# A change to a kernel

A Trainium2 kernel in raw Bass. Each change is traced through the code before it is run; then its result is given, and at the end why.

## The inputs

From the reference program:

~~~python
D_MODEL = 1024
BATCH = 1
SEQ = 1024
DEPTH = 1
DEC_BATCH = 8
DEC_SEQ = 1
PAST_LEN = 8192
PAGE_SIZE = 128
CONV_DIM = D_MODEL // 2
CONV_W = 3
SGU_DIM = D_MODEL - CONV_DIM
SGU_GROUPS = 4
SGU_GROUP_DIM = SGU_DIM // SGU_GROUPS
CHUNK = 128
IN_DIM = 3 * CONV_DIM + 2 * SGU_DIM
PEER_HEADS = 8
N_KEYS = 128
N_EXPERTS = N_KEYS * N_KEYS
PEER_TOPK = 16
D_QUERY = 256
D_HALF = D_QUERY // 2
TOKEN_BLOCK = 128
EPS = 1e-6
kernel_name = 'hybrid_conv_sgu_peer_decode_step'
_drawn_inputs = setup_inputs
def setup_inputs(seed: int = 0) -> dict:
    key = jax.random.key(seed)
    ks = jax.random.split(key, 24)
    def nrm(k, shape, scale):
        return jax.random.normal(k, shape, jnp.float32) * scale
    return {
        'x_prompt': nrm(ks[0], (BATCH, SEQ, D_MODEL), 1.0),
        'x_sample': nrm(ks[1], (DEC_BATCH, DEC_SEQ, D_MODEL), 1.0),
        'state_conv': nrm(ks[2], (DEPTH, DEC_BATCH, CONV_W - 1, CONV_DIM), 1.0),
        'c_prompt': nrm(ks[3], (BATCH, D_MODEL), 1.0),
        'c_sample': nrm(ks[4], (DEC_BATCH, D_MODEL), 1.0),
        'w_ada': nrm(ks[5], (DEPTH, D_MODEL, 6 * D_MODEL), 0.5 * D_MODEL ** -0.5),
        'b_ada': nrm(ks[6], (DEPTH, 6 * D_MODEL), 0.01),
        'g_pre_mix': 1.0 + nrm(ks[7], (DEPTH, D_MODEL), 0.05),
        'w_in': nrm(ks[8], (DEPTH, D_MODEL, IN_DIM), D_MODEL ** -0.5),
        'conv_w': nrm(ks[9], (DEPTH, CONV_DIM, CONV_W), CONV_W ** -0.5),
        'sgu_norm_g': 1.0 + nrm(ks[10], (DEPTH, SGU_DIM), 0.05),
        'w_s': nrm(ks[11], (DEPTH, SGU_GROUPS, CHUNK, CHUNK), CHUNK ** -0.5),
        'b_s': 1.0 + nrm(ks[12], (DEPTH, SGU_GROUPS, CHUNK), 0.1),
        'w_out': nrm(ks[13], (DEPTH, D_MODEL, D_MODEL), D_MODEL ** -0.5),
        'g_post_mix': 1.0 + nrm(ks[14], (DEPTH, D_MODEL), 0.05),
        'g_pre_ffn': 1.0 + nrm(ks[15], (DEPTH, D_MODEL), 0.05),
        'w_q': nrm(ks[16], (DEPTH, D_MODEL, PEER_HEADS * D_QUERY), D_MODEL ** -0.5),
        'sub_keys': nrm(ks[17], (DEPTH, PEER_HEADS, 2, N_KEYS, D_HALF), D_HALF ** -0.5),
        'expert_u': nrm(ks[18], (DEPTH, N_EXPERTS, D_MODEL), D_MODEL ** -0.5),
        'expert_v': nrm(ks[19], (DEPTH, N_EXPERTS, D_MODEL), D_MODEL ** -0.5),
        'g_post_ffn': 1.0 + nrm(ks[20], (DEPTH, D_MODEL), 0.05),
    }
def setup_inputs(seed=0):
    import zlib
    import numpy as np
    out = dict(_drawn_inputs(seed))
    spreads = {}
    factors = {'g_post_ffn': 4.083}
    for name, (base, spread) in spreads.items():
        noise = np.random.default_rng([zlib.crc32(name.encode()), seed]).standard_normal(out[name].shape)
        drawn = base * np.exp(spread * noise) if base else spread * noise
        out[name] = __import__('jax').numpy.asarray(drawn.astype(out[name].dtype))
    for name, factor in factors.items():
        out[name] = (out[name] * factor).astype(out[name].dtype)
    return out
~~~

## The kernel

This version passes the check below. Parts that the changes do not touch are left out, as marked.

~~~python
import numpy as np
from contextlib import ExitStack
import concourse.bass as bass
from concourse import mybir
F32 = mybir.dt.float32
BF16 = mybir.dt.bfloat16
U32 = mybir.dt.uint32
ALU = mybir.AluOpType
ACT = mybir.ActivationFunctionType
AX = mybir.AxisListType.X
ds = bass.ds
P = 128
D = 1024
KD = D // P
SEQ = 1024
NS = 8
# ... lines 17 to 20 left out
HEADS = 8
KEYS = 128
TOPK = 16
QCOLS = 2 * KEYS
HALF = 512
# ... lines 26 to 29 left out
SHIFT1, SCALE1, GATE1, SHIFT2, SCALE2, GATE2 = range(6)
class Steps:
    def __init__(self, eng, sem, base=0):
        self.eng, self.sem, self.base, self.n = eng, sem, base, 0
    def did(self, ins):
        ins.then_inc(self.sem, 1)
        self.n += 1
        return ins
    def settle(self, back=0):
        self.eng.wait_ge(self.sem, self.base + self.n - back)
def build(nc, t):
    scratch = {
        "mod": nc.dram_tensor("mod_rows", (9, 6, D), F32, kind="Internal").ap(),
        "x1": nc.dram_tensor("x1_rows", (NBLK * P, D), F32, kind="Internal").ap(),
        "h2": nc.dram_tensor("h2_rows", (NBLK * P, D), F32, kind="Internal").ap(),
    }
    with ExitStack() as ctx:
        ident = ctx.enter_context(nc.sbuf_tensor("ident", [P, P], F32))
        keysT = ctx.enter_context(nc.sbuf_tensor("keysT", [P, HEADS * 2, KEYS], F32))
        wide = ctx.enter_context(nc.sbuf_tensor("wide", [P, KD * IN_DIM], F32))
        w_in = wide[:, :].rearrange("p (k n) -> p k n", k=KD)
        w_q = wide[:, 0:KD * HEADS * QCOLS].rearrange("p (k n) -> p k n", k=KD)
# ... lines 52 to 58 left out
def condition(nc, t, scratch, ident, w_in, w_out, wsT, keysT):
    ROWS = NS + 1
    CHUNKS = 6 * D // HALF
    RING = 3
    QUADS = 4
    Q = P // QUADS
    PER = D // HALF
    with ExitStack() as ctx:
        def sb(name, shape, dt=F32):
            return ctx.enter_context(nc.sbuf_tensor(name, shape, dt))
        def sem(name):
            return ctx.enter_context(nc.semaphore(name))
# ... lines 71 to 76 left out
        mod = sb("mod", [P, CHUNKS, P])
# ... lines 78 to 84 left out
        x1 = sb("s_x1", [P, PER, P])
        h2 = h
        before = sb("s_before", [P, 2, P])
# ... lines 88 to 96 left out
        eps = sb("s_eps", [P, 1])
# ... lines 98 to 100 left out
        ps_wsT = ctx.enter_context(nc.psum_tensor("ps_wsT", [P, G, P], F32))
        ps_ada = [ctx.enter_context(nc.psum_tensor(f"ps_ada{r}", [P, P], F32)) for r in range(RING)]
        ps_p = ctx.enter_context(nc.psum_tensor("s_ps_p", [P, D], F32))
        ps_o = ctx.enter_context(nc.psum_tensor("s_ps_o", [P, PER, P], F32))
        ps_cT = ps_T[:, 0:KD * ROWS].rearrange("p (k r) -> p k r", r=ROWS)
        ps_sum = ps_T[:, HALF - 1:HALF]
        turned_rows = ps_T[:, 0:PER * P]
        ps_b, ps_c, ps_h, ps_u, ps_v = [ps_p[:, n * P:(n + 1) * P] for n in range(5)]
# ... lines 109 to 115 stand in the diff
        ws_landed = sem("ws_landed")
        keys_landed = sem("keys_landed")
        loaded = sem("s_loaded")
        win_landed = sem("win_landed")
        wout_landed = sem("wout_landed")
        ada_landed = [sem(f"ada_landed{r}") for r in range(RING)]
        silu_done = sem("silu_done")
        const_done = sem("const_done")
# ... lines 124 to 130 left out
        ada_done = [sem(f"ada_done{r}") for r in range(RING)]
        ada_added = [sem(f"ada_added{r}") for r in range(RING)]
# ... lines 133 to 150 left out
        def _(sp):
            sp.dma_start(c_rows[0:NS, :], t["c_sample"]).then_inc(c_landed, 16)
            sp.dma_start(c_rows[NS:ROWS, :], t["c_prompt"]).then_inc(c_landed, 16)
# ... lines 154 to 161 left out
            sp.wait_ge(const_done, CONSTS)
            sp.dma_start(scratch["h2"][SEQ:SEQ + P, :].rearrange("p (a c) -> p a c", c=P),
                         zero[:, :].rearrange("p (a c) -> p a c", a=1).to_broadcast([P, KD, P])).then_inc(zero_stored, 16)
# ... lines 165 to 180 left out
            for j in range(QUADS):
                sp.dma_start(sample_rows(scratch["x1"], j), x1[Q * j:Q * j + NS, :, :]).then_inc(stored, 16)
            sp.wait_ge(zero_stored, 16)
            sp.wait_ge(row_step, SAMPLE_H2)
            for j in range(QUADS):
                sp.dma_start(sample_rows(scratch["h2"], j), h2[Q * j:Q * j + NS, :, :]).then_inc(stored, 16)
# ... lines 187 to 276 left out
            def turn(rows):
                for n in range(PER):
                    last = pe.transpose(turned_rows[:, n * P:(n + 1) * P], rows[:, n, :], ident[:, :])
                last.then_inc(turned, 1)
# ... lines 281 to 403 left out
def mix_prompt(nc, t, scratch, ident, w_in, w_out, wsT, w_q):
    with ExitStack() as ctx:
        def sb(name, shape, dt=F32):
            return ctx.enter_context(nc.sbuf_tensor(name, shape, dt))
        def sem(name):
            return ctx.enter_context(nc.semaphore(name))
# ... lines 410 to 413 left out
        rows = [sb(f"rows{i}", [P, D]) for i in range(2)]
# ... lines 415 to 428 left out
        eps = sb("eps", [P, 1])
# ... lines 430 to 445 left out
        const_done = sem("mconst_done")
# ... lines 447 to 687 left out
        def _(pe):
# ... lines 689 to 693 left out
            def turn(h, b):
                pe.wait_ge(xn_done, 1 + 4 * h + b + 1)
                if h and b == 0:
                    pe.wait_ge(gated_done, 4 * h)
                    pe.wait_ge(mixed_kept, 1 + 4 * h)
                if b >= 2:
                    pe.wait_ge(hT_done, 4 * h + b - 1)
                for k in range(KD):
                    last = pe.transpose(ps_xT[b % 2][k // 4][:, k % 4 * P:(k % 4 + 1) * P],
                                        rows[b % 2][:, k * P:(k + 1) * P], ident[:, :])
                last.then_inc(xT_done, 1)
            def mixed(h, b):
                pe.wait_ge(vn_done, 1 + 4 * h + b + 1)
                pe.wait_ge(mixed_kept, 1 + 4 * h + b)
                for g in range(G):
                    pe.matmul(ps_mixed[:, g * P:(g + 1) * P], v_norm[:, g * P:(g + 1) * P], wsT[:, g, :],
                              start=True, stop=False)
                    last = pe.matmul(ps_mixed[:, g * P:(g + 1) * P], ones_row[:, :],
                                     bs_row[:, g * P:(g + 1) * P], start=False, stop=True)
                last.then_inc(mixed_done, 1)
            for b in range(TB):
                turn(0, b)
            for h in range(PASSES):
                for b in range(TB):
# ... lines 718 to 724 left out
                    for k in range(KD):
                        last = pe.matmul(ps_v[b % 2][:, :], hT[:, k, b * P:(b + 1) * P],
                                         w_in[:, k, 3 * CONV + CONV:IN_DIM], start=(k == 0), stop=(k == KD - 1))
                    last.then_inc(v_done, 1)
# ... lines 729 to 752 left out
                for b in range(TB):
# ... lines 754 to 758 left out
                    for n in range(2):
                        for k in range(KD):
                            last = pe.matmul(ps_o[b % 2][:, n * HALF:(n + 1) * HALF], yT[:, k, b * P:(b + 1) * P],
                                             w_out[:, k, n * HALF:(n + 1) * HALF], start=(k == 0), stop=(k == KD - 1))
                    last.then_inc(o_done, 1)
def peer(nc, t, scratch, ident, w_q, spare, keysT):
    RING = 8
    CAND = TOPK * TOPK
# ... lines 767 to 773 stand in the diff
        def sem(name):
            return ctx.enter_context(nc.semaphore(name))
        h2_in = sb("h2_in", [P, D])
        h2T = sb("h2T", [P, KD, P])
        u_rows = spare + [sb(f"u_rows{s}", [P, D]) for s in range(len(spare), RING)]
        v_rows = [sb(f"v_rows{s}", [P, D]) for s in range(RING)]
# ... lines 780 to 785 left out
        top_f = sb("top_f", [P, 2, TOPK])
        cand = sb("cand", [P, TOPK, TOPK])
        cand_less = sb("cand_less", [P, CAND])
        pair_v = sb("pair_v", [P, TOPK])
        pair_i = sb("pair_i", [P, TOPK], U32)
        pair_hl = sb("pair_hl", [P, 2, TOPK], U32)
        pair_f = sb("pair_f", [P, 2, TOPK])
        pick = sb("pick", [P, 2, TOPK, TOPK])
# ... lines 794 to 811 stand in the diff
        out_rows = sb("out_rows", [P, D])
        gate2_b = sb("gate2_b", [P, D])
        gate2_s = sb("gate2_s", [P, D])
        zeros = sb("zeros", [P, HALF], BF16)
        gain2 = v_rows[0]
        ps_x = ctx.enter_context(nc.psum_tensor("ps_x", [P, D], F32))
        ps_y = ctx.enter_context(nc.psum_tensor("ps_y", [P, D], F32))
# ... lines 819 to 831 stand in the diff
        xs_landed = sem("xs_landed")
        u_landed = [sem(f"u_landed{s}") for s in range(RING)]
        v_landed = [sem(f"v_landed{s}") for s in range(RING)]
        v_used = sem("v_used")
        const_done = sem("p_const_done")
        gate2_done = sem("gate2_done")
        h2_turned = sem("h2_turned")
        h2T_done = sem("h2T_done")
        x_kept = sem("x_kept")
        q_done = sem("q_done")
        q_copied = sem("q_copied")
        qT_done = sem("qT_done")
        qT_copied = sem("qT_copied")
        s_done = sem("s_done")
        s_copied = sem("s_copied")
        head_step = sem("head_step")
        soft_step = sem("soft_step")
        exp_done = sem("exp_done")
# ... lines 850 to 856 stand in the diff
        weight_turned = sem("weight_turned")
        spread_done = sem("spread_done")
        y_done = sem("y_done")
        y_ssq = sem("y_ssq")
        y_std = sem("y_std")
        y_inverse = sem("y_inverse")
        y_used = sem("y_used")
        out_done = sem("out_done")
        out_stored = sem("out_stored")
        block = ctx.enter_context(nc.Block())
        @block.sync
        def _(sp):
            def load_x1(b):
# ... lines 870 to 882 stand in the diff
                sp.wait_ge(h2_turned, 2 * b + 2)
                sp.wait_ge(x_kept, b + 1)
                sp.dma_start(h2_in[:, :], scratch["h2"][(b + 1) * P:(b + 2) * P, :]).then_inc(h2_landed, 16)
# ... lines 886 to 907 stand in the diff
                pool.indirect_dma_start(u_rows[g % RING][:, :], None, t["expert_u"][0],
                                        bass.IndirectOffsetOnAxis(ap=idx, axis=0)).then_inc(u_landed[g % RING], 16)
            def gather_v(g, idx):
                if g >= RING:
# ... lines 912 to 944 stand in the diff
                    act.wait_ge(h2_turned, 2 * blk + n + 1)
                    nc.scalar.activation(h2T[:, 4 * n:4 * n + 4, :], ps[:, :, :], ACT.Copy).then_inc(h2T_done, 1)
# ... lines 947 to 955 stand in the diff
                nc.scalar.activation(qT_sb[:, :], flat_b[:, 0:QCOLS], ACT.Copy).then_inc(qT_copied, 1)
                act.wait_ge(s_done, hd + 1)
                if hd:
# ... lines 959 to 1032 stand in the diff
                    own.settle(back=1)
                    own.did(dve.match_replace(s_less[:, p, :], top_v[:, p, 0:8], s_sb[:, p, :], LOWEST))
                for p in range(2):
                    own.did(dve.max_index(top_i[:, p, 0:8], top_v[:, p, 0:8], s_sb[:, p, :]))
                assert own.n == SEARCHED, own.n
                own.settle(back=2)
                for p in range(2):
                    own.did(dve.max(top_v[:, p, 8:16], s_less[:, p, :]))
# ... lines 1041 to 1048 left out
                flat = cand[:, :, :].rearrange("p a b -> p (a b)")
# ... lines 1050 to 1066 left out
                for p in range(2):
                    own.did(dve.tensor_tensor(
                        pick[:, p, :, :], count[:, :].rearrange("p (o r) -> p o r", o=1).to_broadcast([P, TOPK, TOPK]),
                        pair_f[:, p, :].rearrange("p (k o) -> p k o", o=1).to_broadcast([P, TOPK, TOPK]),
                        ALU.is_equal))
                for p in range(2):
                    own.settle(back=1)
                    own.did(dve.tensor_tensor(
                        pick[:, p, :, :], pick[:, p, :, :],
                        top_f[:, p:p + 1, :].to_broadcast([P, TOPK, TOPK]), ALU.mult))
                for p in range(2):
# ... lines 1078 to 1157 stand in the diff
                pe.wait_ge(h2_landed, 16 * blk + 16)
                for n, ps in enumerate((ps_a, ps_b)):
                    if blk:
                        pe.wait_ge(s_copied if n == 0 else qT_copied, HEADS * blk)
# ... lines 1162 to 1169 stand in the diff
                for k in range(KD):
# ... lines 1171 to 1248 stand in the diff
_OUTS = [("y_prompt", (1, SEQ, D)), ("y_sample", (NS, 1, D)), ("new_conv_prompt", (1, 1, 2, CONV)),
         ("new_conv_sample", (1, NS, 2, CONV)), ("sgu_v_sample", (1, NS, 1, CONV))]
def kernel(**inputs):
    import concourse.bacc as _bacc
# ... lines 1253 to 1264 left out
~~~

## The check

Each version is built for the chip and then run in the instruction-level simulator with its race detector on. The run must end, and the outputs must be finite and agree with the reference within bounds. A version can fail by a data race, a semaphore race, a deadlock, NaN or inf, wrong values, a read of memory that it has not written, or a refusal by the build. The simulator fills memory that was never written with NaN and refuses most reads of bytes that still belong to an earlier tile.

## Change 1, to the kernel above

~~~diff
--- before.py
+++ after.py
@@ -109,7 +109,7 @@
         def quad(ap, j):
             return ap.rearrange("r (n j c) -> r n j c", j=QUADS, c=P)[:, :, j, :]
         def sample_rows(ap, j):
-            return ap[SEQ:SEQ + P, :].rearrange("(a i) (n j c) -> a i n j c", i=32, j=QUADS, c=P)[:, 0:2, :, j, :]
+            return ap[SEQ:SEQ + NS, :].rearrange("r (n j c) -> r n j c", j=QUADS, c=P)[:, :, j, :]
         c_landed = sem("c_landed")
         b_landed = sem("b_landed")
         gains_landed = sem("gains_landed")
@@ -767,7 +767,11 @@
     CHAIN = 28
     SEARCHED = 6
     NB = SEQ // P
-    QUADS = P // 4
+    WIDE = 2 * TOPK
+    TILES = P // 4
+    QUADS = TILES // 4
+    ROUNDS = 4 * NB
+    KEPT = 4
     with ExitStack() as ctx:
         def sb(name, shape, dt=F32):
             return ctx.enter_context(nc.sbuf_tensor(name, shape, dt))
@@ -794,18 +798,24 @@
         pick_f = sb("pick_f", [P, 2, TOPK])
         count_i = sb("count_i", [P, TOPK], mybir.dt.int32)
         count = sb("count", [P, TOPK])
-        expert_f = sb("expert_f", [P, HEADS * TOPK])
-        best = sb("best", [P, HEADS, TOPK])
-        gate = sb("gate", [P, 2, HEADS, TOPK])
-        total = sb("total", [P, HEADS])
-        inverse = sb("inverse", [P, HEADS])
-        u_idx = [sb(f"u_idx{i}", [P, P], U32) for i in range(2)]
-        v_idx = [sb(f"v_idx{i}", [P, P], U32) for i in range(2)]
-        gateT = sb("gateT", [P, P])
-        dot = sb("dot", [P, 2, P])
-        act_u = sb("act_u", [P, P])
-        weight = sb("weight", [P, P])
-        spread = sb("spread", [P, 4 * 32 * 32])
+        expert_f = [sb(f"expert_f{i}", [P, 4, WIDE]) for i in range(2)]
+        best = sb("best", [P, 2, TOPK])
+        gate = [sb(f"gate{i}", [P, 2, TOPK]) for i in range(KEPT + 1)]
+        gate_four = [sb(f"gate_four{i}", [P, 4, WIDE]) for i in range(2)]
+        total = sb("total", [P, 2])
+        inverse = sb("inverse", [P, 2])
+        u_idx = [sb(f"u_idx{i}", [P, WIDE], U32) for i in range(KEPT)]
+        v_idx = [sb(f"v_idx{i}", [P, TILES], U32) for i in range(KEPT)]
+        s_idx = sb("s_idx", [P, 4, 2], U32)
+        gateT = sb("gateT", [P, 4, 2])
+        dot = sb("dot", [P, 2, WIDE])
+        act_u = sb("act_u", [P, WIDE])
+        weight = sb("weight", [P, 4, WIDE])
+        spread = [sb(f"spread{i}", [P, TILES * 32]) for i in range(2)]
+        dot_s = sb("dot_s", [P, 4, 2])
+        act_s = sb("act_s", [P, 4, 2])
+        weight_s = sb("weight_s", [P, 4, 2])
+        spread_s = sb("spread_s", [P, 4 * 2 * 32])
         y_stat = sb("y_stat", [P, 3])
         eps = sb("p_eps", [P, 1])
         x1_in = sb("x1_in", [P, D])
@@ -819,13 +829,24 @@
         ps_a = ctx.enter_context(nc.psum_tensor("ps_a", [P, 4, P], F32))
         ps_b = ctx.enter_context(nc.psum_tensor("ps_b2", [P, 4, P], F32))
         ps_w = ctx.enter_context(nc.psum_tensor("ps_w", [P, 4, P], F32))
+        ps_t = ctx.enter_context(nc.psum_tensor("ps_t", [P, 4, P], F32))
         flat_a = ps_a[:, :, :].rearrange("p a b -> p (a b)")
         flat_b = ps_b[:, :, :].rearrange("p a b -> p (a b)")
-        ps_weight, ps_expert, ps_gate = ps_w[:, 0, :], ps_w[:, 1, :], ps_w[:, 2, :]
-        def diagonal(n):
-            return spread[:, :].rearrange("p (j x) -> p j x", j=4)[:, :, 0:33 * (n - 1) + 1:33]
-        def sample_row(n):
-            return 32 * (n % 4) + n // 4
+        ps_weight, ps_expert, ps_gate = ps_t[:, 0, :], ps_w[:, 1, :], ps_w[:, 2, :]
+        def tile_at(i):
+            return QUADS * (i % 4) + i // 4
+        def diagonal(ap, groups, tiles, a):
+            rows = ap[32 * a:32 * a + 32, :].rearrange("p (g x) -> p g x", g=groups)
+            return rows[:, :, a:a + 36 * (tiles - 1) + 1:36]
+        def found_in(n):
+            if n < 0:
+                return (0, 1)
+            return [hd // 2 for hd in heads_of(n) if hd % 2]
+        def heads_of(n):
+            if n < ROUNDS - 4:
+                return range(2 * n + 4, 2 * n + 6)
+            first = 2 * (ROUNDS - 4) + 4 + 3 * (n - ROUNDS + 4)
+            return range(first, first + 3)
         gains_landed = sem("p_gains_landed")
         h2_landed = sem("h2_landed")
         x1_landed = sem("x1_landed")
@@ -850,7 +871,13 @@
         picked_turned = sem("picked_turned")
         u_idx_ready = sem("u_idx_ready")
         v_idx_ready = sem("v_idx_ready")
-        gateT_ready = sem("gateT_ready")
+        s_idx_ready = sem("s_idx_ready")
+        gate_four_done = sem("gate_four_done")
+        sample_dots = sem("sample_dots")
+        sample_gelu = sem("sample_gelu")
+        sample_weight = sem("sample_weight")
+        sample_spread = sem("sample_spread")
+        sample_used = sem("sample_used")
         dots_done = sem("dots_done")
         gelu_done = sem("gelu_done")
         weight_done = sem("weight_done")
@@ -870,13 +897,12 @@
                 if b < NB:
                     sp.dma_start(x1_in[:, :], scratch["x1"][b * P:(b + 1) * P, :]).then_inc(x1_landed, 16)
                 else:
-                    for j in range(4):
-                        sp.dma_start(x1_in[32 * j:32 * j + 2, :], scratch["x1"][SEQ + 32 * j:SEQ + 32 * j + 2, :]
-                                     ).then_inc(x1_landed, 16)
+                    sp.dma_start(x1_in[0:NS, :], scratch["x1"][SEQ:SEQ + NS, :]).then_inc(x1_landed, 16)
             def rows_of(b):
                 sp.wait_ge(out_done, b + 1)
                 sp.dma_start(t["y_prompt"][0, b * P:(b + 1) * P, :], out_rows[:, :]).then_inc(out_stored, 16)
-                load_x1(b + 1)
+                if b + 1 < NB - 1:
+                    load_x1(b + 1)
             sp.dma_start(h2_in[:, :], scratch["h2"][0:P, :]).then_inc(h2_landed, 16)
             load_x1(0)
             for b in range(NB):
@@ -886,22 +912,26 @@
                 if b >= 2:
                     rows_of(b - 2)
             sp.wait_ge(q_done, HEADS * (NB + 1))
-            for n in range(NS):
-                row = SEQ + sample_row(n)
-                sp.dma_start(w_q[:, n, 0:D], scratch["h2"][row:row + 1, :].to_broadcast([P, D])).then_inc(xs_landed, 16)
+            for m in range(2):
+                for a in range(4):
+                    row = SEQ + 4 * m + a
+                    sp.dma_start(w_q[32 * a:32 * a + 32, m, 0:D], scratch["h2"][row:row + 1, :].to_broadcast([32, D])
+                                 ).then_inc(xs_landed, 16)
             rows_of(NB - 2)
-            rows_of(NB - 1)
+            load_x1(NB)
+            sp.wait_ge(out_done, NB)
+            sp.dma_start(t["y_sample"][:, 0, :], out_rows[0:NS, :]).then_inc(out_stored, 16)
+            load_x1(NB - 1)
             sp.wait_ge(out_done, NB + 1)
-            for j in range(4):
-                sp.dma_start(t["y_sample"][2 * j:2 * j + 2, 0, :], out_rows[32 * j:32 * j + 2, :]).then_inc(out_stored, 16)
-            sp.wait_ge(out_stored, 16 * (NB + 4))
+            sp.dma_start(t["y_prompt"][0, (NB - 1) * P:NB * P, :], out_rows[:, :]).then_inc(out_stored, 16)
+            sp.wait_ge(out_stored, 16 * (NB + 1))
         @block.gpsimd
         def _(pool):
             pool.memset(eps[:, :], EPS).then_inc(const_done, 1)
             pool.iota(count_i[:, :], pattern=[[1, TOPK]], base=0, channel_multiplier=0).then_inc(const_done, 1)
             pool.memset(zeros[:, :], 0.0).then_inc(const_done, 1)
-            pool.memset(gate2_s[:, :], 0.0).then_inc(const_done, 1)
-            pool.memset(spread[:, :], 0.0).then_inc(const_done, 1)
+            for zeroed in (*spread, spread_s):
+                pool.memset(zeroed[:, :], 0.0).then_inc(const_done, 1)
             def gather_u(g, idx):
                 if g >= RING:
                     pool.wait_ge(dots_done, g - RING + 1)
@@ -912,33 +942,31 @@
                     pool.wait_ge(v_used, (g - RING) // 4 + 1)
                 pool.indirect_dma_start(v_rows[g % RING][:, :], None, t["expert_v"][0],
                                         bass.IndirectOffsetOnAxis(ap=idx, axis=0)).then_inc(v_landed[g % RING], 16)
-            for b in range(NB + 1):
-                for i in range(P):
-                    if b < NB:
+            for n in range(ROUNDS + 1):
+                for i in range(WIDE):
+                    if n < ROUNDS:
                         if i == 0:
-                            pool.wait_ge(u_idx_ready, b + 1)
-                        gather_u(P * b + i, u_idx[b % 2][:, i:i + 1])
+                            pool.wait_ge(u_idx_ready, n + 1)
+                        gather_u(WIDE * n + i, u_idx[n % KEPT][:, i:i + 1])
                     elif i < NS:
                         if i == 0:
-                            pool.wait_ge(v_idx_ready, NB + 1)
-                        r = sample_row(i)
-                        gather_u(P * b + i, v_idx[b % 2][:, r:r + 1])
-                    if b >= 1:
+                            pool.wait_ge(s_idx_ready, 4)
+                        gather_u(WIDE * n + i, s_idx[:, i // 2, i % 2:i % 2 + 1])
+                    if n >= 1:
                         if i == 0:
-                            pool.wait_ge(v_idx_ready, b)
+                            pool.wait_ge(v_idx_ready, n)
                             pool.wait_ge(gate2_done, 2)
-                        r = sample_row(i)
-                        gather_v(P * (b - 1) + i, v_idx[(b - 1) % 2][:, r:r + 1])
-            for i in range(NS):
-                r = sample_row(i)
-                gather_v(P * NB + i, v_idx[NB % 2][:, r:r + 1])
+                        m = tile_at(i)
+                        g = TILES * (n - 1) + i
+                        gather_v(g if n < ROUNDS or i < TILES // 2 else g + NS, v_idx[(n - 1) % KEPT][:, m:m + 1])
+                        if n == ROUNDS and i == TILES // 2 - 1:
+                            for e in range(NS):
+                                gather_v(g + 1 + e, s_idx[:, e // 2, e % 2:e % 2 + 1])
         @block.scalar
         def _(act):
             act.dma_start(gate2_b[:, :], scratch["mod"][NS:NS + 1, GATE2, :].to_broadcast([P, D])).then_inc(gains_landed, 16)
-            act.wait_ge(const_done, 5)
-            for j in range(4):
-                act.dma_start(gate2_s[32 * j:32 * j + 2, :], scratch["mod"][2 * j:2 * j + 2, GATE2, :]
-                              ).then_inc(gains_landed, 16)
+            act.wait_ge(const_done, 6)
+            act.dma_start(gate2_s[0:NS, :], scratch["mod"][0:NS, GATE2, :]).then_inc(gains_landed, 16)
             act.dma_start(gain2[:, :], t["g_post_ffn"][0:1, :].to_broadcast([P, D])).then_inc(gains_landed, 16)
             def turn(blk):
                 for n, ps in enumerate((ps_a, ps_b)):
@@ -947,9 +975,11 @@
             def keep_x(blk):
                 act.wait_ge(h2_landed, 16 * blk + 16)
                 if blk:
-                    act.wait_ge(dots_done, P * blk)
+                    act.wait_ge(dots_done, WIDE * 4 * blk)
                 nc.scalar.activation(ps_x[:, :], h2_in[:, :], ACT.Copy).then_inc(x_kept, 1)
             def keep_head(hd):
+                if hd % HEADS == 0 and hd:
+                    turn(hd // HEADS)
                 act.wait_ge(q_done, hd + 1)
                 nc.scalar.activation(q_sb[:, :], flat_a[:, 0:QCOLS], ACT.Copy).then_inc(q_copied, 1)
                 act.wait_ge(qT_done, hd + 1)
@@ -959,74 +989,93 @@
                     act.wait_ge(head_step, CHAIN * (hd - 1) + SEARCHED)
                 nc.scalar.activation(s_sb[:, :, :].rearrange("p a b -> p (a b)"), flat_a[:, 0:QCOLS], ACT.Copy
                                      ).then_inc(s_copied, 1)
-            def picked(blk):
-                act.wait_ge(head_step, CHAIN * HEADS * (blk + 1))
-                if blk < NB:
-                    if blk >= 2:
-                        act.wait_ge(dots_done, P * (blk - 1))
-                    nc.scalar.activation(u_idx[blk % 2][:, :], expert_f[:, :], ACT.Copy).then_inc(u_idx_ready, 1)
-                act.wait_ge(soft_step, 4 * blk + 1)
-                nc.scalar.activation(gate[:, blk % 2, :, :], gate[:, blk % 2, :, :], ACT.Exp).then_inc(exp_done, 1)
-                act.wait_ge(picked_turned, blk + 1)
-                if blk >= 2:
-                    act.wait_ge(v_used, QUADS * (blk - 1))
-                nc.scalar.activation(v_idx[blk % 2][:, :], ps_expert, ACT.Copy).then_inc(v_idx_ready, 1)
-                if blk == NB:
-                    nc.scalar.activation(gateT[:, :], ps_gate, ACT.Copy).then_inc(gateT_ready, 1)
-            def gelu(blk):
-                act.wait_ge(dots_done, P * (blk + 1))
-                nc.scalar.activation(act_u[:, :], dot[:, blk % 2, :], ACT.Gelu).then_inc(gelu_done, 1)
-            def keep_weight(blk):
-                act.wait_ge(weight_turned, blk + 1)
-                nc.scalar.activation(diagonal(32), ps_weight.rearrange("p (j i) -> p j i", j=4), ACT.Copy
-                                     ).then_inc(spread_done, 1)
-            def normalise(b):
+            def picked(n):
+                if n < ROUNDS:
+                    act.wait_ge(head_step, CHAIN * 2 * (n + 1))
+                    if n >= KEPT:
+                        act.wait_ge(dots_done, WIDE * (n - KEPT + 1))
+                    nc.scalar.activation(u_idx[n % KEPT][:, :], expert_f[n % 2][:, 0, :], ACT.Copy).then_inc(u_idx_ready, 1)
+                act.wait_ge(soft_step, 4 * n + 1)
+                nc.scalar.activation(gate[n % (KEPT + 1)][:, :, :], gate[n % (KEPT + 1)][:, :, :], ACT.Exp).then_inc(exp_done, 1)
+            def keep_picked(n):
+                act.wait_ge(picked_turned, n + 1)
+                if KEPT <= n < ROUNDS:
+                    act.wait_ge(v_used, QUADS * (n - KEPT + 1))
+                for a in range(4):
+                    rows = slice(32 * a, 32 * a + 32)
+                    dst = v_idx[n % KEPT][rows, :] if n < ROUNDS else s_idx[rows, n - ROUNDS, :]
+                    tiles = TILES if n < ROUNDS else 2
+                    last = nc.scalar.activation(dst, ps_expert[rows, a:a + 4 * (tiles - 1) + 1:4], ACT.Copy)
+                    if n >= ROUNDS:
+                        last = nc.scalar.activation(gateT[rows, n - ROUNDS, :], ps_gate[rows, a:a + 5:4], ACT.Copy)
+                last.then_inc(v_idx_ready if n < ROUNDS else s_idx_ready, 1)
+            def gelu(n):
+                act.wait_ge(dots_done, WIDE * (n + 1))
+                if n:
+                    act.wait_ge(weight_done, n)
+                nc.scalar.activation(act_u[:, :], dot[:, n % 2, :], ACT.Gelu).then_inc(gelu_done, 1)
+            def keep_weight(n):
+                act.wait_ge(weight_turned, n + 1)
+                if n >= 2:
+                    act.wait_ge(v_used, QUADS * (n - 1))
+                for a in range(4):
+                    src = ps_weight[32 * a:32 * a + 32, a:P:4].rearrange("p (j r) -> p j r", j=4)
+                    last = nc.scalar.activation(diagonal(spread[n % 2], 4, QUADS, a), src, ACT.Copy)
+                last.then_inc(spread_done, 1)
+            def normalise(ps, b, rows):
                 if b:
                     act.wait_ge(out_stored, 16 * b)
                 act.wait_ge(y_done, b + 1)
-                nc.scalar.activation(out_rows[:, :], ps_y[:, :], ACT.Square, accum_out=y_stat[:, 0:1]).then_inc(y_ssq, 1)
+                nc.scalar.activation(out_rows[rows, :], ps[rows, :], ACT.Square, accum_out=y_stat[rows, 0:1]
+                                     ).then_inc(y_ssq, 1)
                 act.wait_ge(y_ssq, b + 1)
-                nc.scalar.activation(y_stat[:, 1:2], y_stat[:, 0:1], ACT.Sqrt, scale=1.0 / D, bias=eps[:, 0:1]
+                nc.scalar.activation(y_stat[rows, 1:2], y_stat[rows, 0:1], ACT.Sqrt, scale=1.0 / D, bias=eps[rows, 0:1]
                                      ).then_inc(y_std, 1)
             keep_x(0)
             turn(0)
-            for h in range(HEADS):
-                keep_head(h)
-            picked(0)
-            for b in range(NB + 1):
-                if 1 <= b < NB:
-                    keep_x(b)
-                if b >= 1:
-                    gelu(b - 1)
-                if b >= 2:
-                    normalise(b - 2)
-                if b < NB:
-                    turn(b + 1)
-                if b >= 1:
-                    keep_weight(b - 1)
-                if b < NB:
-                    for h in range(HEADS):
-                        keep_head(HEADS * (b + 1) + h)
-                    picked(b + 1)
-            act.wait_ge(dots_done, P * NB + NS)
-            nc.scalar.activation(act_u[:, 0:NS], dot[:, NB % 2, 0:NS], ACT.Gelu).then_inc(gelu_done, 1)
-            normalise(NB - 1)
-            normalise(NB)
+            for hd in range(4):
+                keep_head(hd)
+                if hd % 2:
+                    picked(hd // 2)
+            for n in range(ROUNDS + 1):
+                if n % 4 == 0 and 4 <= n < ROUNDS:
+                    keep_x(n // 4)
+                if n >= 1:
+                    gelu(n - 1)
+                if n % 4 == 1 and n >= 5:
+                    normalise(ps_y, n // 4 - 1, slice(0, P))
+                if n >= 1:
+                    keep_weight(n - 1)
+                for found in found_in(n - 1):
+                    keep_picked(found)
+                if n < ROUNDS:
+                    for hd in heads_of(n):
+                        keep_head(hd)
+                        if hd % 2:
+                            picked(hd // 2)
+            act.wait_ge(sample_dots, NS)
+            nc.scalar.activation(act_s[:, :, :], dot_s[:, :, :], ACT.Gelu).then_inc(sample_gelu, 1)
+            act.wait_ge(sample_weight, 1)
+            for a in range(4):
+                last = nc.scalar.activation(diagonal(spread_s, 4, 2, a), weight_s[32 * a:32 * a + 32, :, :], ACT.Copy)
+            last.then_inc(sample_spread, 1)
+            normalise(ps_x, NB - 1, slice(0, NS))
+            normalise(ps_y, NB, slice(0, P))
         @block.vector
         def _(dve):
-            dve.wait_ge(gains_landed, 16 * 6)
+            dve.wait_ge(gains_landed, 16 * 3)
             dve.tensor_tensor(gate2_b[:, :], gate2_b[:, :], gain2[:, :], ALU.mult).then_inc(gate2_done, 1)
-            dve.tensor_tensor(gate2_s[:, :], gate2_s[:, :], gain2[:, :], ALU.mult).then_inc(gate2_done, 1)
-            dve.wait_ge(const_done, 5)
+            dve.tensor_tensor(gate2_s[0:NS, :], gate2_s[0:NS, :], gain2[0:NS, :], ALU.mult).then_inc(gate2_done, 1)
+            dve.wait_ge(const_done, 6)
             dve.tensor_copy(count[:, :], count_i[:, :]).then_inc(gate2_done, 1)
             dve.wait_ge(gate2_done, 3)
-            def retrieve(blk, h):
-                hd = HEADS * blk + h
+            def retrieve(hd):
+                h, n = hd % 2, hd // 2
                 own = Steps(dve, head_step, CHAIN * hd)
                 dve.wait_ge(s_copied, hd + 1)
-                if h == 0 and blk:
-                    dve.wait_ge(picked_turned, blk)
-                    dve.wait_ge(u_idx_ready, blk)
+                if h == 0 and n >= 2:
+                    dve.wait_ge(picked_turned, n - 1)
+                    dve.wait_ge(u_idx_ready, min(n - 1, ROUNDS))
                 for p in range(2):
                     own.did(dve.max(top_v[:, p, 0:8], s_sb[:, p, :]))
                 for p in range(2):
@@ -1078,80 +1127,79 @@
                     own.settle(back=1)
                     own.did(dve.tensor_reduce(pick_f[:, p, :], pick[:, p, :, :], AX, ALU.add))
                 own.settle()
-                own.did(dve.scalar_tensor_tensor(out=expert_f[:, h * TOPK:(h + 1) * TOPK], in0=pick_f[:, 0, :],
-                                                 scalar=float(KEYS), in1=pick_f[:, 1, :], op0=ALU.mult, op1=ALU.add))
+                own.did(dve.scalar_tensor_tensor(out=expert_f[n % 2][:, :, h * TOPK:(h + 1) * TOPK],
+                                                 in0=pick_f[:, 0:1, :].to_broadcast([P, 4, TOPK]), scalar=float(KEYS),
+                                                 in1=pick_f[:, 1:2, :].to_broadcast([P, 4, TOPK]),
+                                                 op0=ALU.mult, op1=ALU.add))
                 own.settle()
                 assert own.n == CHAIN, own.n
-            def center(blk):
-                own = Steps(dve, soft_step, 4 * blk)
-                own.did(dve.tensor_tensor(gate[:, blk % 2, :, :], best[:, :, :],
-                                          best[:, :, 0:1].to_broadcast([P, HEADS, TOPK]), ALU.subtract))
-            def soften(blk):
-                own = Steps(dve, soft_step, 4 * blk + 1)
-                dve.wait_ge(exp_done, blk + 1)
-                own.did(dve.tensor_reduce(total[:, :], gate[:, blk % 2, :, :], AX, ALU.add))
+            def soften(n):
+                own = Steps(dve, soft_step, 4 * n)
+                kept = gate[n % (KEPT + 1)][:, :, :]
+                own.did(dve.tensor_tensor(kept, best[:, :, :], best[:, :, 0:1].to_broadcast([P, 2, TOPK]), ALU.subtract))
+                dve.wait_ge(exp_done, n + 1)
+                own.did(dve.tensor_reduce(total[:, :], kept, AX, ALU.add))
                 own.settle()
                 own.did(dve.reciprocal(inverse[:, :], total[:, :]))
                 own.settle()
-                own.did(dve.tensor_tensor(gate[:, blk % 2, :, :], gate[:, blk % 2, :, :],
-                                          inverse[:, :].rearrange("p (h o) -> p h o", o=1).to_broadcast([P, HEADS, TOPK]),
-                                          ALU.mult))
+                own.did(dve.tensor_tensor(kept, kept, inverse[:, :].rearrange("p (h o) -> p h o", o=1).to_broadcast(
+                    [P, 2, TOPK]), ALU.mult))
                 own.settle()
-            def product(blk, k, x):
-                g = P * blk + k
+                if n >= ROUNDS:
+                    dve.wait_ge(picked_turned, n - 1)
+                    flat = kept.rearrange("p h k -> p (h k)").rearrange("p (o k) -> p o k", o=1)
+                    dve.tensor_copy(gate_four[n % 2][:, :, :], flat.to_broadcast([P, 4, WIDE])).then_inc(gate_four_done, 1)
+            def product(g, x, acc, done):
                 rows = u_rows[g % RING]
                 dve.wait_ge(u_landed[g % RING], 16 * (g // RING) + 16)
-                dve.tensor_tensor_reduce(rows[:, :], rows[:, :], x, 1.0, 0.0, ALU.mult, ALU.add,
-                                         dot[:, blk % 2, k:k + 1]).then_inc(dots_done, 1)
-            def weigh(blk):
-                dve.wait_ge(gelu_done, blk + 1)
-                if blk:
-                    dve.wait_ge(weight_turned, blk)
-                dve.tensor_tensor(weight[:, :], act_u[:, :], gate[:, blk % 2, :, :].rearrange("p h k -> p (h k)"),
-                                  ALU.mult).then_inc(weight_done, 1)
-            def weigh_samples():
-                dve.wait_ge(gelu_done, NB + 1)
-                dve.wait_ge(gateT_ready, 1)
-                dve.wait_ge(v_used, QUADS * (NB - 1) + 2)
-                dve.tensor_tensor(diagonal(2).rearrange("p j i -> p i j"),
-                                  act_u[:, 0:NS].rearrange("p (i j) -> p i j", j=4),
-                                  gateT[:, :].rearrange("p (j i) -> p i j", j=4)[:, 0:2, :], ALU.mult
-                                  ).then_inc(spread_done, 1)
-            def emit(b, gate2):
+                dve.tensor_tensor_reduce(rows[:, :], rows[:, :], x, 1.0, 0.0, ALU.mult, ALU.add, acc).then_inc(done, 1)
+            def weigh(n):
+                dve.wait_ge(gelu_done, n + 1)
+                if n:
+                    dve.wait_ge(weight_turned, n)
+                flat = gate[n % (KEPT + 1)][:, :, :].rearrange("p h k -> p (h k)").rearrange("p (o k) -> p o k", o=1)
+                dve.tensor_tensor(weight[:, :, :],
+                                  act_u[:, :].rearrange("p (o k) -> p o k", o=1).to_broadcast([P, 4, WIDE]),
+                                  flat.to_broadcast([P, 4, WIDE]), ALU.mult).then_inc(weight_done, 1)
+            def emit(ps, b, rows, gate2):
                 dve.wait_ge(y_std, b + 1)
-                dve.reciprocal(y_stat[:, 2:3], y_stat[:, 1:2]).then_inc(y_inverse, 1)
+                dve.reciprocal(y_stat[rows, 2:3], y_stat[rows, 1:2]).then_inc(y_inverse, 1)
                 dve.wait_ge(y_inverse, b + 1)
-                dve.scalar_tensor_tensor(out=out_rows[:, :], in0=ps_y[:, :], scalar=y_stat[:, 2:3], in1=gate2[:, :],
-                                         op0=ALU.mult, op1=ALU.mult).then_inc(y_used, 1)
+                dve.scalar_tensor_tensor(out=out_rows[rows, :], in0=ps[rows, :], scalar=y_stat[rows, 2:3],
+                                         in1=gate2[rows, :], op0=ALU.mult, op1=ALU.mult).then_inc(y_used, 1)
                 dve.wait_ge(y_used, b + 1)
-                dve.wait_ge(x1_landed, 16 * b + 16 if b < NB else 16 * NB + 64)
-                dve.tensor_tensor(out_rows[:, :], out_rows[:, :], x1_in[:, :], ALU.add).then_inc(out_done, 1)
-            for h in range(HEADS):
-                retrieve(0, h)
-            center(0)
-            soften(0)
-            for b in range(NB):
-                dve.wait_ge(x_kept, b + 1)
-                for k in range(P):
-                    product(b, k, ps_x[:, :])
-                    if b >= 1 and k == 1:
-                        weigh(b - 1)
-                    if b >= 2 and k == 5:
-                        emit(b - 2, gate2_b)
-                    if k % 12 == 11 and k // 12 < HEADS:
-                        retrieve(b + 1, k // 12)
-                    if k == 98:
-                        center(b + 1)
-                    if k == 100:
-                        soften(b + 1)
-            weigh(NB - 1)
+                dve.wait_ge(x1_landed, 16 * b + 16)
+                dve.tensor_tensor(out_rows[rows, :], out_rows[rows, :], x1_in[rows, :], ALU.add).then_inc(out_done, 1)
+            def search(hd):
+                retrieve(hd)
+                if hd % 2:
+                    soften(hd // 2)
+            search(0)
+            search(1)
+            for n in range(ROUNDS):
+                if n % 4 == 0:
+                    dve.wait_ge(x_kept, n // 4 + 1)
+                heads = list(heads_of(n))
+                places = (16, 28) if len(heads) == 2 else (12, 23, 31)
+                for k in range(WIDE):
+                    product(WIDE * n + k, ps_x[:, :], dot[:, n % 2, k:k + 1], dots_done)
+                    if n >= 1 and k == 1:
+                        weigh(n - 1)
+                    if n % 4 == 1 and n >= 5 and k == 5:
+                        emit(ps_y, n // 4 - 1, slice(0, P), gate2_b)
+                    if n == 0 and k in (3, 9):
+                        search(2 if k == 3 else 3)
+                    if k in places:
+                        search(heads[places.index(k)])
+            weigh(ROUNDS - 1)
             dve.wait_ge(xs_landed, 16 * NS)
-            for n in range(NS):
-                product(NB, n, w_q[:, n, 0:D])
-            emit(NB - 2, gate2_b)
-            weigh_samples()
-            emit(NB - 1, gate2_b)
-            emit(NB, gate2_s)
+            for e in range(NS):
+                product(WIDE * ROUNDS + e, w_q[:, e % 2, 0:D], dot_s[:, e // 2, e % 2:e % 2 + 1], sample_dots)
+            dve.wait_ge(sample_gelu, 1)
+            dve.wait_ge(s_idx_ready, 4)
+            dve.tensor_tensor(weight_s[:, :, :], act_s[:, :, :], gateT[:, :, :], ALU.mult).then_inc(sample_weight, 1)
+            emit(ps_x, NB - 1, slice(0, NS), gate2_s)
+            emit(ps_y, NB, slice(0, P), gate2_b)
         @block.tensor
         def _(pe):
             def turn(blk):
@@ -1162,8 +1210,10 @@
                     for k in range(4):
                         last = pe.transpose(ps[:, k, :], h2_in[:, (4 * n + k) * P:(4 * n + k + 1) * P], ident[:, :])
                     last.then_inc(h2_turned, 1)
-            def queries(blk, h):
-                hd = HEADS * blk + h
+            def queries(hd):
+                blk, h = hd // HEADS, hd % HEADS
+                if h == 0 and blk:
+                    turn(blk)
                 pe.wait_ge(h2T_done, 2 * blk + 2)
                 if hd:
                     pe.wait_ge(s_copied, hd)
@@ -1171,78 +1221,98 @@
                     last = pe.matmul(flat_a[:, 0:QCOLS], h2T[:, k, :], w_q[:, k, h * QCOLS:(h + 1) * QCOLS],
                                      start=(k == 0), stop=(k == KD - 1))
                 last.then_inc(q_done, 1)
-            def turn_queries(blk, h):
-                pe.wait_ge(q_copied, HEADS * blk + h + 1)
+            def turn_queries(hd):
+                pe.wait_ge(q_copied, hd + 1)
                 for p in range(2):
                     last = pe.transpose(flat_b[:, p * P:(p + 1) * P], q_sb[:, p * P:(p + 1) * P], ident[:, :])
                 last.then_inc(qT_done, 1)
-            def scores(blk, h):
-                pe.wait_ge(qT_copied, HEADS * blk + h + 1)
+            def scores(hd):
+                h = hd % HEADS
+                pe.wait_ge(qT_copied, hd + 1)
                 for p in range(2):
                     last = pe.matmul(flat_a[:, p * P:(p + 1) * P], qT_sb[:, p * P:(p + 1) * P], keysT[:, 2 * h + p, :],
                                      start=True, stop=True)
                 last.then_inc(s_done, 1)
-            def turn_picked(blk):
-                pe.wait_ge(head_step, CHAIN * HEADS * (blk + 1))
-                if blk:
-                    pe.wait_ge(v_idx_ready, blk)
-                if blk < NB:
-                    pe.transpose(ps_expert, expert_f[:, :], ident[:, :]).then_inc(picked_turned, 1)
-                else:
-                    pe.wait_ge(soft_step, 4 * blk + 4)
-                    pe.transpose(ps_expert, expert_f[:, :], ident[:, :])
-                    pe.transpose(ps_gate, gate[:, blk % 2, :, :].rearrange("p h k -> p (h k)"), ident[:, :]
-                                 ).then_inc(picked_turned, 1)
-            def turn_weight(blk):
-                pe.wait_ge(weight_done, blk + 1)
-                pe.transpose(ps_weight, weight[:, :], ident[:, :]).then_inc(weight_turned, 1)
-            def bound(first):
+            def turn_picked(n):
+                pe.wait_ge(head_step, CHAIN * 2 * (n + 1))
+                if n:
+                    pe.wait_ge(v_idx_ready, min(n, ROUNDS))
+                    if n > ROUNDS:
+                        pe.wait_ge(s_idx_ready, n - ROUNDS)
+                last = pe.transpose(ps_expert, expert_f[n % 2][:, :, :].rearrange("p a k -> p (a k)"), ident[:, :])
+                if n >= ROUNDS:
+                    pe.wait_ge(gate_four_done, n - ROUNDS + 1)
+                    last = pe.transpose(ps_gate, gate_four[n % 2][:, :, :].rearrange("p a k -> p (a k)"), ident[:, :])
+                last.then_inc(picked_turned, 1)
+            def turn_weight(n):
+                pe.wait_ge(weight_done, n + 1)
+                if n:
+                    pe.wait_ge(spread_done, n)
+                pe.transpose(ps_weight, weight[:, :, :].rearrange("p a k -> p (a k)"), ident[:, :]
+                             ).then_inc(weight_turned, 1)
+            def bound(ps, first):
                 for c in range(2):
-                    last = pe.matmul(ps_y[:, c * HALF:(c + 1) * HALF], zeros[:, 0:P], zeros[:, :], start=first,
+                    last = pe.matmul(ps[:, c * HALF:(c + 1) * HALF], zeros[:, 0:P], zeros[:, :], start=first,
                                      stop=not first, skip_group_check=True)
                 return last
-            def open_sum(blk):
-                if blk:
-                    pe.wait_ge(y_used, blk)
-                bound(True)
-                pe.wait_ge(spread_done, blk + 1)
-            def quad(blk, i):
-                g = P * blk + 4 * i
+            def quad(n, i, late=0):
+                g = TILES * n + 4 * i + late
                 for j in range(4):
                     pe.wait_ge(v_landed[(g + j) % RING], 16 * (g // RING) + 16)
                 for c in range(2):
                     for j in range(4):
+                        m = tile_at(4 * i + j)
                         last = pe.matmul(ps_y[32 * j:32 * j + 32, c * HALF:(c + 1) * HALF],
-                                         spread[:, 1024 * j + 32 * i:1024 * j + 32 * i + 32],
+                                         spread[n % 2][:, 32 * m:32 * m + 32],
                                          v_rows[(g + j) % RING][:, c * HALF:(c + 1) * HALF], start=False, stop=False,
                                          skip_group_check=True)
                 last.then_inc(v_used, 1)
-            pe.wait_ge(const_done, 5)
+            def sample_sums():
+                pe.wait_ge(sample_spread, 1)
+                bound(ps_x, True)
+                for e in range(NS):
+                    g = TILES * (ROUNDS - 1) + TILES // 2 + e
+                    pe.wait_ge(v_landed[g % RING], 16 * (g // RING) + 16)
+                    for c in range(2):
+                        last = pe.matmul(ps_x[0:32, c * HALF:(c + 1) * HALF], spread_s[:, 32 * e:32 * e + 32],
+                                         v_rows[g % RING][:, c * HALF:(c + 1) * HALF], start=False, stop=False,
+                                         skip_group_check=True)
+                    if e % 4 == 3:
+                        last.then_inc(v_used, 1)
+                bound(ps_x, False).then_inc(y_done, 1)
+            def head_parts(hd):
+                return [(f, hd) for f in (queries, turn_queries, scores)]
+            pe.wait_ge(const_done, 6)
             turn(0)
-            for h in range(HEADS):
-                queries(0, h)
-                turn_queries(0, h)
-                scores(0, h)
-            turn_picked(0)
-            for b in range(NB + 1):
-                if b < NB:
-                    turn(b + 1)
-                if b >= 1:
-                    turn_weight(b - 1)
-                    open_sum(b - 1)
+            for hd in range(4):
+                for f, of in head_parts(hd):
+                    f(of)
+            for n in range(ROUNDS + 1):
+                if n >= 1:
+                    turn_weight(n - 1)
+                    if n % 4 == 1:
+                        if n >= 5:
+                            pe.wait_ge(y_used, n // 4)
+                        bound(ps_y, True)
+                for found in found_in(n - 1):
+                    turn_picked(found)
+                if n >= 1:
+                    pe.wait_ge(spread_done, n)
+                heads = list(heads_of(n)) if n < ROUNDS else []
+                first = 1 if len(heads) == 2 else 0
+                parts = [x for hd in heads for x in head_parts(hd)]
                 for i in range(QUADS):
-                    if b >= 1:
-                        quad(b - 1, i)
-                    if b < NB and i < 3 * HEADS:
-                        (queries, turn_queries, scores)[i % 3](b + 1, i // 3)
-                    if b < NB and i == 27:
-                        turn_picked(b + 1)
-                if b >= 1:
-                    bound(False).then_inc(y_done, 1)
-            open_sum(NB)
-            for i in range(2):
-                quad(NB, i)
-            bound(False).then_inc(y_done, 1)
+                    if n >= 1:
+                        if n == ROUNDS and i == QUADS // 2:
+                            sample_sums()
+                        quad(n - 1, i, NS if n == ROUNDS and i >= QUADS // 2 else 0)
+                    if first <= i < first + len(parts):
+                        f, of = parts[i - first]
+                        f(of)
+                for f, of in parts[QUADS - first:]:
+                    f(of)
+                if n >= 4 and n % 4 == 0:
+                    bound(ps_y, False).then_inc(y_done, 1)
 _INS = ["x_prompt", "x_sample", "state_conv", "c_prompt", "c_sample", "w_ada", "b_ada", "g_pre_mix", "w_in", "conv_w",
         "sgu_norm_g", "w_s", "b_s", "w_out", "g_post_mix", "g_pre_ffn", "w_q", "sub_keys", "expert_u", "expert_v",
         "g_post_ffn"]
~~~

### Trace

1. Hunks in order.
 - `sample_rows`: the DRAM view becomes rows SEQ..SEQ+7, shape [8, 2, 128].
 - Constants: TILES=32, QUADS=8, ROUNDS=32, WIDE=32, KEPT=4.
 - Buffers: `expert_f`, `gate`, `gate_four`, `u_idx`, `v_idx` and `spread` become rings; `s_idx`, `dot_s`, `act_s`, `weight_s`, `spread_s` are new.
 - PSUM: `ps_t` is new and takes `ps_weight`.
 - Helpers `tile_at`, `diagonal`, `found_in`, `heads_of`; six semaphores replace `gateT_ready`.
 - SP: x1/y_sample handling, xs loads by quadrant, end order. Pool: per-round gathers with sample gathers inside round 32.
 - ACT, DVE, PE: loops over 33 rounds; sample sums go into `ps_x`.

2. Space. PSUM: `ps_x` 2, `ps_y` 2, `ps_a`, `ps_b`, `ps_w`, `ps_t` one each, which is 8 banks, exactly what a partition has. In SBUF `spread` falls from 16384 to 8192 bytes per partition and `spread_s` adds 1024; the other tiles shrink overall.

3. DRAM rows. Source `x1[Q * j:Q * j + NS, :, :]` is [8,2,128], the same as the new view. Rows SEQ..SEQ+7 of x1 are all written, and `load_x1(NB)` reads just those. For h2 the other 120 rows hold zeros, and the sample store follows `sp.wait_ge(zero_stored, 16)`.

4. Head schedule. `heads_of(0)`=4,5; `heads_of(27)`=58,59; rounds 28..31 give 60-62, 63-65, 66-68, 69-71. With 0..3 up front that is 72 heads, 36 pairs. `found_in(n-1)` gives iteration 0: 0,1; 1: 2; 28: 29; 29: 30; 30: 31,32; 31: 33; 32: 34,35. Every pair appears once, after its search.

5. Layout. `weight` holds four copies, so row 32a+k of the transpose is expert k. `keep_weight` takes tokens a+4(8j+r) and writes column 256j+36r+a, that is 32(8j+r) plus 4r+a; the largest offset is 252+3=255, in range. `quad` uses m=`tile_at(4i+j)`=8j+i and writes `ps_y[32 * j:...]`, row 4i+a, token 32j+4i+a=4m+a. `v_idx[32a+k, m]` is expert k of token 4m+a. They agree. For samples, `spread_s` column 64q+36m+a is tile e=2q+m, row 4m+a; `w_q[32a.., m]` holds h2 row 4m+a. Those agree too.

6. Could a ring slot be overwritten early? `gate` has 5 slots: pair 35 takes slot 0, last held by pair 30. `weigh(30)` runs in round 31 at k=1, and pair 35 is softened at k=31, behind the `head_step` waits on its own later increments that DVE passes in between. ACT's Exp of pair 35 also follows `keep_weight(30)`, which waits for `weight_turned` 31. `u_idx` slot n%4 waits for `dots_done` 32(n-3). `v_idx` waits for `v_used` 8(n-3), and `spread[n%2]` for 8(n-1): each covers the last user. `expert_f[n%2]` waits for `picked_turned` n-1 and `u_idx_ready`. `act_u` waits for `weight_done`; `dot` is covered by the `gelu_done` wait one round earlier.

7. `ps_w` is rewritten after `v_idx_ready` min(n,32), then `s_idx_ready` n-32: pair 33 needs 1, from `keep_picked(32)`. `ps_t` is rewritten after `spread_done` n. Several ACT copies share one increment on the last; the ScalarE queue is strict FIFO, as the Trainium skill states under PSUM, so the last one stands for its predecessors. No open access remains in these banks.

8. Start-up deadlock? DVE searches 0 and 1; `picked(0)` makes `u_idx`, so round 0 products run. Searches 2 and 3 come at k=3 and 9. PE's `turn_picked(1)` needs `head_step` of four heads and `v_idx_ready` 1 from `keep_picked(0)`, which needs only `turn_picked(0)`. `retrieve(4)` at k=16 needs `picked_turned` 1. It moves.

9. Middle round, n=5. `weigh(4)` at k=1 needs `gelu(4)`, which needs dots 160, already done. PE waits for `y_used` 1, which `emit(ps_y, 0, ...)` gives at k=5; ACT does `normalise` before `keep_weight(4)`, so no ring closes. DVE at k=5 needs gather i=5, behind `gather_v(132)`, which waits for `v_used` 32, reached in iteration 4. At k=16 the first head's scores follow quad 3, needing v gathers to i=15, behind u gather i=15, which waits for dots of k≤8. At k=28 quad 6 needs i=27 and dots to k≤20.

10. Three-head rounds, n=28. Scores of 60, 61 and 62 come after quads 2, 5 and 7; places 12, 23 and 31. Quad 7 needs u gather 31, which waits for the product at k=23. ACT's `picked(30)` waits for search 61, which depends on quad 5 only, and precedes `keep_head(62)`, needed at i=7. In round 29 head 64 triggers PE `turn(8)`; h2 block 8 was loaded after `x_kept` 8 in iteration 28. `retrieve(64)` needs `picked_turned` 31, made by `turn_picked(30)` at the head of PE iteration 29. `soften(35)` needs 34, from iteration 31. No cycle.

11. Last round. Quads 0..3 use g=992..1007. Pool then gathers samples at 1008..1015, waiting for `v_used` 251 and 252, which are quads 2 and 3 of this round (248+4=252). Shifted gathers start at 1016; the first eight wait for 253 and 254, given by `sample_sums` at e=3 and 7, and the last eight for 255 and 256, given by quads 4 and 5. `quad(..., late=8)` reads from 1016: same numbering. `gather_u(1031)` waits for `dots_done` 1024, its exact total. The samples need `s_idx_ready` 4 from `keep_picked(35)`, independent of this round's v gathers.

12. Is `ps_x` free for `sample_sums`? It waits for `sample_spread`, which follows `sample_weight`, after every `ps_x` product on DVE. `bound(ps_x, True)` starts the sums, clearing both banks' bits on all partitions.

13. Tail counts. `y_done`: 7 blocks by n=28, samples 8, block 7 ninth; ACT and DVE use b=7 for samples and b=8 for the block. `x1_landed`: blocks 0..6 give 112, samples 128, block 7 144. `out_stored` ends at 144=16*9. `load_x1(NB - 1)` follows `out_done` 8, so `x1_in` is free.

14. Initialisation. `const_done` is 3 memset/iota plus 3 spreads = 6, and all three waits say 6. `gains_landed` 48 matches three DMAs. `gate2_s` is no longer zeroed, but only rows 0..7 are read, all loaded. `s_idx`, `gateT`, `dot_s` are filled in every quadrant.

15. Lines writing `best[...]` in `retrieve` are left out, and nothing rests on them. No fault was found; the riskiest access is `sample_sums` sharing the v ring mid-round, closed by `gather_v(g if n < ROUNDS or i < TILES // 2 else g + NS, ...)` with matching `late`. The forecast is a pass.

Verdict before the run: it passes the check (chance of passing: 86 in 100).

### Result

The version passed the check. It also gave the right result on a Trainium2 chip.

## Why change 1 passed

A near version failed with a data race:

~~~text
PsumBankConflict: PSUM bank conflict (core 0): Activation READ(ps_w) and the earlier PE WRITE(ps_w) both use PSUM bank 6, partitions 0-31, and nothing orders them: the earlier instruction is PE instruction #1177 and engine Activation is only synchronized with PE instructions through #1174.
Prior Instruction I-18013 :  PE Matmult wait:S[v_idx_ready]>=2 out=[dt.float32@ps_w_set+128:[[512, 128], [1, 128]]] in=[dt.float32@ident_set:[[128, 128], [1, 128]], dt.float32@expert_f0_set:[[128, 128], [1, 128]]] start_tensor_calc=True stop_tensor_calc=True is_transpose=True tile_size=(128, 128) tile_position=(0, 0)  update:S[picked_turned]++1
[cut]
~~~

From that version to this one:

~~~diff
--- before.py
+++ after.py
@@ -830,7 +830,8 @@
         ps_b = ctx.enter_context(nc.psum_tensor("ps_b2", [P, 4, P], F32))
         ps_w = ctx.enter_context(nc.psum_tensor("ps_w", [P, 4, P], F32))
+        ps_t = ctx.enter_context(nc.psum_tensor("ps_t", [P, 4, P], F32))
         flat_a = ps_a[:, :, :].rearrange("p a b -> p (a b)")
         flat_b = ps_b[:, :, :].rearrange("p a b -> p (a b)")
-        ps_weight, ps_expert, ps_gate = ps_w[:, 0, :], ps_w[:, 1, :], ps_w[:, 2, :]
+        ps_weight, ps_expert, ps_gate = ps_t[:, 0, :], ps_w[:, 1, :], ps_w[:, 2, :]
         def tile_at(i):
             return QUADS * (i % 4) + i // 4
~~~

The easiest place to break is PE iteration n. `turn_weight(n - 1)` writes `ps_weight`, then `turn_picked(found)` writes `ps_expert`, and only afterwards comes `pe.wait_ge(spread_done, n)`. ACT's `keep_weight(n - 1)` waits for `weight_turned` and reads `ps_weight` in that same window. Nothing orders its read against the picked transpose.

What keeps it right is `ps_t`, a [P, 4, P] fp32 tensor that fills a 2 KiB bank, with `ps_weight` in `ps_t[:, 0, :]`. The bank that PE writes in `turn_picked` is then not the bank ACT reads in `keep_weight`. `ps_t` is rewritten only after `spread_done` n, and `ps_w` only after `v_idx_ready` or `s_idx_ready`.

In the near version all three views lay in `ps_w`. The message shows a PE transpose of `expert_f0` to `ps_w` +128, waiting for `v_idx_ready>=2`. That is `turn_picked(2)`, from `found_in(0)` in iteration 1. The ACT read is likely `keep_weight(0)`; the message gives no index.

The deciding rule is the Trainium skill's PSUM page: two engines must not access one bank and quadrant together, even in disjoint columns. The message applies it. The kernel before the change shared `ps_w` too, but there `open_sum` waited for `spread_done` before `turn_picked` at i == 27.

The trace in hindsight. The forecast was right. Step 7 decided it: it closed `ps_w` by `v_idx_ready` and `s_idx_ready`, and `ps_t` by `spread_done`. It never asked what would happen if the two views shared a bank, and step 15 called `sample_sums` the riskiest access instead.

Step 1, "six semaphores replace": seven are added, `sample_used` among them. The same step says that `u_idx` and `v_idx` become rings and that DVE loops over 33 rounds: both had two slots already, `gate_four` is new, and DVE's loop is `range(ROUNDS)`, 32 rounds.

Step 8, "needs only `turn_picked(0)`": in ACT's order `keep_picked(0)` also stands behind `picked(1)`, which waits for searches 2 and 3. Those come at k=3 and 9, so the start-up still moves.

Step 9, "dots of k≤8": the u gather at i=15 waits for 168 dots, so k≤7. "dots to k≤20": i=27 waits for 180, so k≤19. Neither changes the deadlock argument.

Step 15, "nothing rests on them": `soften` reads `best`, so the gate values do rest on those left-out lines, and the trace could not check them.

The pass settles the start-up and three-head-round deadlock questions for the simulator, and the chip run gave the right result.

To carry over. When a change moves a PE write into a PSUM tensor ahead of a wait that used to precede it, check every other view in that 2 KiB bank for a reader on another engine, not only the columns written.
